# A change to a kernel

A Trainium2 kernel in raw Bass. Each change is traced through the code before it is run; then its result is given, and at the end why.

## The inputs

From the reference program:

~~~python
D_MODEL = 1024
BATCH = 1
SEQ = 256
DEPTH = 1
MEM_LEN = 256
D_MIX = D_MODEL
D_RWKV = D_MIX // 2
D_CONV = D_MIX - D_RWKV
RWKV_HEAD = 64
RWKV_HEADS = D_RWKV // RWKV_HEAD
CONV_WIDTH = 31
DECAY_LORA = 64
AAA_LORA = 64
MV_LORA = 32
GATE_LORA = 128
XA_HEADS = 4
XA_HEAD_DIM = D_MODEL // XA_HEADS
D_FF = -(-8 * D_MODEL // (3 * 256)) * 256
RMS_EPS = 1e-6
LN_EPS = 1e-5
GN_EPS = 64e-5
DECAY_SCALE = math.exp(-0.5)
N_RWKV_COLS = 3 * D_RWKV + DECAY_LORA + AAA_LORA + GATE_LORA
N_IN_FIRST = 2 * D_CONV + N_RWKV_COLS
N_IN_REST = N_IN_FIRST + MV_LORA
DEPTH_2 = 2
N_MIXERS = 2
N_A_LAYERS = (DEPTH_2 + N_MIXERS - 1) // N_MIXERS
N_B_LAYERS = DEPTH_2 // N_MIXERS
ATTN_HEAD_DIM = 128
ATTN_HEADS = D_MODEL // ATTN_HEAD_DIM
MOBA_BLOCK = 256
MOBA_TOPK = 3
Q_CHUNK = 128
ROPE_THETA = 10000.0
SSM_EXPAND = 2
SSM_D_INNER = SSM_EXPAND * D_MODEL
SSM_HEAD_DIM = 64
SSM_HEADS = SSM_D_INNER // SSM_HEAD_DIM
SSM_GROUPS = 8
SSM_HEADS_PER_GROUP = SSM_HEADS // SSM_GROUPS
def setup_inputs(seed=0):
    out = dict(first_inputs(seed))
    for name, value in second_inputs(seed + 1).items():
        if name != "x":
            out[name + "_2"] = value
    return out
def setup_inputs(seed=0):
    import zlib
    import numpy as np
    out = dict(_drawn_inputs(seed))
    spreads = {}
    factors = {'conv_ln_b': 3.551,
     'k_k': 7.281,
     'lnx_b': 4.956,
     'ffn1_norm_2': 3.38,
     'ffn2_norm_2': 3.835,
     'attn_q_norm_2': 8.0,
     'attn_k_norm_2': 8.0,
     'ssm_conv_b_2': 4.496,
     'ssm_norm_2': 8.103}
    for name, (base, spread) in spreads.items():
        noise = np.random.default_rng([zlib.crc32(name.encode()), seed]).standard_normal(out[name].shape)
        drawn = base * np.exp(spread * noise) if base else spread * noise
        out[name] = __import__('jax').numpy.asarray(drawn.astype(out[name].dtype))
    for name, factor in factors.items():
        out[name] = (out[name] * factor).astype(out[name].dtype)
    return out
~~~

## The kernel

This version passes the check below. Parts that the changes do not touch are left out, as marked.

~~~python
import math
from collections import namedtuple
from contextlib import ExitStack
import concourse.bass as bass
from concourse import mybir
F32 = mybir.dt.float32
F32R = mybir.dt.float32r
I32 = mybir.dt.int32
ALU = mybir.AluOpType
ACT = mybir.ActivationFunctionType
AX = mybir.AxisListType
P = 128
T = 256
TT = T // P
D = 1024
KC = D // P
# ... lines 17 to 21 left out
G = 8
# ... lines 23 to 34 left out
NSLOTS = _n
PCOLS = [("gain", 80), ("ssm_norm", 16), ("mu", 14), ("w0", 4), ("a0", 4), ("k_k", 4), ("k_a", 4), ("r_k", 4),
         ("lnx_g", 4), ("lnx_b", 4), ("conv_w", 124), ("conv_b", 4), ("ln_g", 4), ("ln_b", 4),
         ("sconv_w", 128), ("sconv_b", 32), ("wa_up", 512), ("g_up", 512), ("w_dt", 256)]
# ... lines 39 to 45 stand in the diff
        out[name] = (at, width)
        at += width
    return out, at
PAT, NP_ = offsets(PCOLS)
RAT, NR_ = offsets(PROWS)
CAT, NC_ = offsets(CCOLS)
def build_program(nc, W, cols, rows, post_gains, consts, x_in, mem_in, pos_in, out):
    with ExitStack() as ctx:
        def sb(name, words, dt=F32):
            return ctx.enter_context(nc.sbuf_tensor(name, [P, words], dt))
        def sem(name):
            return ctx.enter_context(nc.semaphore(name))
        raw = sb("raw_weights", R * 2048)[:].rearrange("p (h n) -> p h n", n=1024)
        w_hi = sb("w_hi", H * 1024, F32R)[:].rearrange("p (h n) -> p h n", n=1024)
# ... lines 60 to 67 stand in the diff
        sg_t = sb("silu_gate", 1024)
        sg = sg_t[:].rearrange("p (q n) -> p q n", q=2)
        post_gain = sb("post_gain", D)
        ptab = sb("ptab", NP_)
        rtab = sb("rtab", NR_)
        ctab = sb("ctab", NC_)
        small = sb("small", 1400)
# ... lines 75 to 84 stand in the diff
            return ptab[:, at:at + n]
        def row(name):
            at, w = RAT[name]
            return rtab[:, at:at + w]
        def cn(name, i=0, n=None):
            at, w = CAT[name]
            n = w if n is None else n
            return ctab[:, at + i:at + i + n]
        ident = cn("ident")
        used_small = [0]
        def sm(n):
            used_small[0] += n
            assert used_small[0] <= 1400
            return small[:, used_small[0] - n:used_small[0]]
        ssq, ms, std, rstd = sm(4), sm(2), sm(2), sm(2)
        warm = sm(1)
        yssq, yms, ystd, yrstd = sm(4), sm(2), sm(2), sm(2)
        def region(at, words):
            assert at + words <= ARENA, (at, words)
            return arena[:, at:at + words]
        o = 0
        pin_r = region(o, 3598); o += 3598
# ... lines 107 to 109 left out
        Q_r = region(o, 3584); o += 3584
        Q = Q_r.rearrange("p (c t) -> p c t", c=14)
        r_f, k_f, v_f = Q_r[:, 0:1024], Q_r[:, 1024:2048], Q_r[:, 2048:3072]
        conv = region(o, 1024); o += 1024
        usig = conv
        MEM = region(o, 2048).rearrange("p (t d) -> p t d", t=TT)
        glu = region(o, 1024); o += 1024
        decay = region(o, 1024); o += 1024
        a_f = region(o, 1024); o += 1024
        g_f = region(o, 1024); o += 1024
        kk = region(o, 1024); o += 1024
        V_t = region(o, 1024).rearrange("p (t d) -> p t d", t=TT); o += 1024
        K_t = xn_t[:, 0:1024].rearrange("p (t d) -> p t d", t=TT)
        B_t = xn_t[:, 1024:2048].rearrange("p (t d) -> p t d", t=TT)
        kept = [region(o + 512 * i, 512) for i in range(8)]; o += 8 * 512
# ... lines 125 to 129 left out
        Zn = region(o, 1024).rearrange("p (q c v) -> p q c v", q=2, c=4); o += 1024
# ... lines 131 to 134 left out
        tmp = region(o, 1024); o += 1024
# ... lines 136 to 139 left out
        YF = YF_r.rearrange("p (c t) -> p c t", c=KC)
        qT = region(0, 2048).rearrange("p (c t) -> p c t", c=KC)
        kT2 = region(2048, 2048).rearrange("p (c t) -> p c t", c=KC)
        v2 = region(4096, 2048).rearrange("p (t d) -> p t d", t=TT)
        q_r = region(6144, 2048)
        k_r = region(8192, 2048)
        kmT = region(14336, 2048).rearrange("p (c t) -> p c t", c=KC)
        vm = region(16384, 2048).rearrange("p (t d) -> p t d", t=TT)
        prob = region(10240, 2048).rearrange("p (s m) -> p s m", s=8)
        probT = region(12288, 2048).rearrange("p (h k t) -> p h k t", h=4, k=2)
        rt1 = region(14336, 2048)
        rt2 = region(16384, 2048)
        o = 0
        xsT_r = region(o, 4096); o += 4096
        xsT = xsT_r.rearrange("p (c t) -> p c t", c=16)
        y_s = xsT_r.rearrange("p (t d) -> p t d", t=TT)
        bcT = region(o, 4096).rearrange("p (c t) -> p c t", c=16); o += 4096
        xtok_r = region(o, 4096); o += 4096
# ... lines 158 to 164 stand in the diff
        xdt = region(o, 512).rearrange("p (q n) -> p q n", q=2); o += 512
        xdec = region(o, 512).rearrange("p (q n) -> p q n", q=2); o += 512
        stT = region(o, 512).rearrange("p (q n) -> p q n", q=2); o += 512
        dx = region(o, 512).rearrange("p (q n) -> p q n", q=2); o += 512
        junk = region(o, 256); o += 256
        posf, trig, turns = sm(TT), sm(256), sm(256)
        nmax, psum_, rsum = sm(8), sm(8), sm(8)
# ... lines 172 to 183 stand in the diff
                 "kmT_ready vm_ready kkraw_ready kksq_ready kksum_done kkmax_ready bonus_in bonus_sum_done "
                 "ab_ready tok_done tok_ready gram_done gram_ready invq_done invq_ready invx_done inv_ready "
                 "ru_done ru_ready u_done u_ready z_done z_ready yc_done yc_ready ynvar_ready ynstd_ready "
# ... lines 187 to 190 left out
                 "ang_ready trig_ready dt_done dt_abs dt_exp dt_ln aneg dta_ready acs_done acs_ready decay2_done "
                 "conv4_ready xbc_ready z_ready2 sT_done sT_ready g_cb g_lt g_w g_y g_st g_stready g_xdt g_xdec "
                 "g_yev ys_sq ys_ms ys_std ysn_ready ysT_done ysT_ready").split()
        S = namedtuple("Signals", NAMES)(*[sem(n) for n in NAMES])
# ... lines 195 to 197 left out
        def ffn_half(f, kind, b):
            at = {"G": 3 * b - 1 if b else 0, "U": 3 * b if b else 1, "D": 3 * b + 4 if b < NB - 1 else 32}[kind]
# ... lines 200 to 203 left out
        def _(pool):
            tt = nc.gpsimd.tensor_tensor
            c16 = lambda ap: ap.rearrange("p (s t) -> p s t", s=16)
            for k in range(3):
                if k:
                    pool.wait_ge(S.gain_read, k)
                else:
                    pool.wait_ge(S.pin_ready, 1)
                pool.dma_start(post_gain[:], post_gains[k:k + 1, :].broadcast_to([P, D])).then_inc(S.gain_loaded, 16)
                if k == 0:
                    for n in range(7):
# ... lines 215 to 220 left out
                        tt(tshift.rearrange("p (c t) -> p c t", c=2), pin[:, n % 4, :, 0:T], pin[:, n % 4, :, 1:T + 1],
                            ALU.subtract).then_inc(S.diff_ready, 1)
# ... lines 223 to 257 left out
            for n in range(2 * G):
# ... lines 259 to 271 left out
                tt(r4(dx[:, b, :]), r4(xtok[:, t, gs]), b4(row("d_skip")[:, 4 * g:4 * g + 4]), ALU.mult)\
                    .then_inc(S.g_dx, 1)
# ... lines 274 to 278 left out
        def _(sp):
# ... lines 280 to 291 left out
            sp.wait_ge(S.x_part, 36)
# ... lines 293 to 295 left out
        def _(pe):
            mm = nc.tensor.matmul
# ... lines 298 to 307 left out
            def products(out, lhs, rhs, start, stop):
                mm(out, lhs[0], rhs[0], start=start, stop=False)
                mm(out, lhs[0], rhs[1], start=False, stop=False)
                return mm(out, lhs[1], rhs[0], start=False, stop=stop)
            def feat_half(n, bank, j, i=0, normed=None):
                pe.wait_ge(S.lo_ready, LOOP * i + n + 1)
                for c in range(KC):
                    if normed is not None and c % 2 == 0:
                        pe.wait_ge(S.hT_ready, 8 * normed + c + 2)
                    cs = slice(c * P, (c + 1) * P)
# ... lines 318 to 323 left out
            def rows_half(n, hi, lo, bank, start, stop, i=0, last_of_x=False):
                pe.wait_ge(S.lo_ready, LOOP * i + n + 1)
                for t in range(TT):
                    ts = slice(t * P, (t + 1) * P)
# ... lines 328 to 331 left out
                    if last_of_x and t == 0:
                        last.then_inc(S.y_first, 1)
# ... lines 334 to 484 left out
            for g in range(NCK):
# ... lines 486 to 505 left out
                if g < NCK - 1:
                    for c in range(4):
                        cs = slice(c * P, (c + 1) * P)
# ... lines 509 to 560 left out
            pe.wait_ge(S.x_part, 4)
# ... lines 562 to 580 left out
            for q, src in enumerate((q_r, k_r)):
# ... lines 582 to 587 left out
                for h in range(8):
                    for t in range(TT):
                        at = h % 2 * T + t * P
                        last = nc.tensor.transpose(PS[:, 4 + h // 2, at:at + P], s3[:, t, h * P:(h + 1) * P], ident)
# ... lines 592 to 594 left out
            pe.wait_ge(S.rounded_ready, 1)
# ... lines 596 to 604 left out
            norm(8)
            for n in range(16):
                bank = [4, 5, 6, 7][n % 4]
                if n >= 4:
# ... lines 609 to 627 stand in the diff
                        pe.wait_ge(S.xbc_ready, 32)
                    else:
                        pe.wait_ge(S.sT_ready, n - 3)
                    for q in range(4):
                        if n < 8:
                            src = xsT[:, n % 4 * 4 + q, n // 4 * P:(n // 4 + 1) * P]
                        else:
                            src = bcT[:, (n - 8) * 4 + q, 0:P]
                        last = nc.tensor.transpose(PS[:, 4 + n % 4, q * P:(q + 1) * P], src, ident)
                    last.then_inc(S.sT_done, 1)
            pe.wait_ge(S.acs_ready, 1)
            rows_matrix("z", 0)
            to_tokens(range(4))
            pe.wait_ge(S.z_ready2, 4)
            rows_matrix("z", 0, first=4)
# ... lines 643 to 660 stand in the diff
                g, t, b = n // 2, n % 2, n % 2
                if t == 0:
                    pe.wait_ge(S.g_xdec, g + 1)
                    if g >= 1:
                        pe.wait_ge(S.g_stready, g)
                    mm(PS[:, 6, 0:256], Btok[:, g, :], xdec[:, g % 2, :], start=True, stop=True).then_inc(S.g_st, 1)
                else:
# ... lines 668 to 670 left out
                    mm(PS[:, 7, 0:256], bcT[:, 8 + g, P:T], stT[:, g % 2, :], start=True, stop=True)
# ... lines 672 to 675 left out
                for r in range(4):
                    last = mm(PS[:, 4 + b, r * 64:(r + 1) * 64], Wd[:, b, r, :], xdt[:, b, r * 64:(r + 1) * 64],
# ... lines 678 to 680 left out
            for n in range(2 * G):
                if n + 1 < 2 * G:
                    front(n + 1)
                back(n)
            def out_transposes(n):
                pe.wait_ge(S.ysn_ready, 2 * n + 2)
                for j in range(2):
                    for t in range(TT):
                        c = 2 * n + j
                        last = nc.tensor.transpose(PS[:, n % 4, j * T + t * P:j * T + (t + 1) * P],
                                                   y_s[:, t, c * P:(c + 1) * P], ident)
# ... lines 692 to 694 left out
            for n in range(8):
                pe.wait_ge(S.ysT_ready, 2 * n + 2)
                for j in range(2):
                    c = (2 * n + j) % KC
                    rows_half(2 * (FIRST["ssm_out"] + n) + j, h_hi[:, c, :], h_lo[:, c, :], 4, n == 0 and j == 0,
# ... lines 700 to 705 left out
        def _(act):
            A = nc.scalar.activation
            cursor = [0]
            def split(last, i=0):
                while cursor[0] <= min(last, 2 * NSLOTS - 1):
# ... lines 711 to 715 left out
                    A(w_hi[:, n % H, :], raw[:, n % (2 * R), :], ACT.Copy).then_inc(S.hi_ready, 1)
# ... lines 717 to 722 left out
            def stats(k, src=X, parts=0):
                for t in range(TT):
                    for h in range(2):
                        hs = slice(h * 512, (h + 1) * 512)
                        if parts:
                            act.wait_ge(S.x_part, 4 * (parts - 1) + 2 * t + h + 1)
# ... lines 729 to 740 left out
            def ysquare(k, bank, name, slot):
                for t in range(TT):
                    if t:
                        done(act, name, slot)
                    else:
                        act.wait_ge(S.y_first, k + 1)
# ... lines 747 to 791 left out
            act.dma_start(ctab[:], consts).then_inc(S.consts_loaded, 16)
            act.dma_start(ptab[:], cols).then_inc(S.params_loaded, 16)
            act.dma_start(rtab[:], rows.broadcast_to([P, NR_])).then_inc(S.rows_loaded, 16)
            act.dma_start(pos_i[:], pos_in).then_inc(S.pos_loaded, 16)
            act.wait_ge(S.warm_ready, 1)
# ... lines 797 to 804 left out
            for n in range(11):
# ... lines 806 to 811 left out
                elif n < 9:
                    A(glu[:, (n - 7) * 512:(n - 6) * 512], PS[:, n % 4, :], ACT.Copy).then_inc(S.pin_ready, 1)
# ... lines 814 to 836 left out
                if n == 4:
                    act.wait_ge(S.g_done, 1)
                    A(g_f, PS[:, 6:8, :].rearrange("p a b -> p (a b)"), ACT.Copy).then_inc(S.g_ready, 1)
# ... lines 840 to 844 left out
            for i, (bank, dst, t) in enumerate(((0, V_t, 0), (1, V_t, 1), (2, K_t, 0), (3, K_t, 1),
                                                (6, B_t, 0), (7, B_t, 1))):
                if i % 2 == 0:
                    A(dst[:, t, :], PS[:, bank, :], ACT.Copy).then_inc(S.tok_ready, 1)
            act.wait_ge(S.ang_ready, 1)
            A(trig, trig, ACT.Sin).then_inc(S.trig_ready, 1)
            for lv in range(5):
                for t in range(TT):
                    act.wait_ge(S.invq_done, 2 * lv + t + 1)
                    A(Qis[t], PS[:, 3 * t, :], ACT.Copy).then_inc(S.invq_ready, 1)
            for g in range(NCK):
                t, cp = g // 2, 64 * (g % 2)
                act.wait_ge(S.ru_done, g + 1)
                A(RU[cp:cp + 64, :], PS[cp:cp + 64, 0, :], ACT.Copy).then_inc(S.ru_ready, 1)
                act.wait_ge(S.u_done, g + 1)
                A(U[cp:cp + 64, :], PS[cp:cp + 64, 1, :], ACT.Copy).then_inc(S.u_ready, 1)
                act.wait_ge(S.yc_done, g + 1)
                A(Y[cp:cp + 64, t, :], PS[cp:cp + 64, 2, :], ACT.Copy).then_inc(S.yc_ready, 1)
# ... lines 863 to 865 left out
            for c in range(4):
                A(YF[:, c, :], PS[:, 6 + c // 2, c % 2 * T:(c % 2 + 1) * T], ACT.Silu, bias=pc("ln_b", c),
                  scale=pc("ln_g", c)).then_inc(S.convY_ready, 1)
            act.wait_ge(S.convY_ready, 4)
            A(h_hi[:, 0:4, :], YF[:, 0:4, :], ACT.Copy).then_inc(S.yf_hi, 1)
# ... lines 871 to 873 left out
            for n in range(2):
                cs = slice(4 + 2 * n, 6 + 2 * n)
                act.wait_ge(S.yT_ready, n + 1)
                A(h_hi[:, cs, :], YF[:, cs, :], ACT.Copy).then_inc(S.yf_hi, 1)
# ... lines 878 to 892 left out
            for b in range(4):
                A(vm[:, b // 2, b % 2 * 512:(b % 2 + 1) * 512], PS[:, b, :], ACT.Copy).then_inc(S.vm_ready, 1)
            to_h(2)
            for n in range(4):
                when_done("wq", n)
                A(qT[:, 2 * n:2 * n + 2, :], PS[:, n, :].rearrange("p (c t) -> p c t", c=2), ACT.Copy)\
                    .then_inc(S.qT_ready, 1)
            attention(0, 1.0 / 16, False)
            def outputs(a, first, banks):
                for n in range(banks):
                    act.wait_ge(S.o_done, [0, 4, 6][a] + n + 1)
                    A(h_hi[:, first + 2 * n:first + 2 * n + 2, :], PS[:, n, :].rearrange("p (c t) -> p c t", c=2),
                      ACT.Copy).then_inc(S.o_hi, 1)
# ... lines 906 to 915 left out
            for q, (dst, bank) in enumerate(((q_r, 0), (k_r, 4))):
                when_done("qk"[q], 3)
                for b in range(4):
                    A(dst[:, b * 512:(b + 1) * 512], PS[:, bank + b, :], ACT.Copy).then_inc(S.qk_evac, 1)
# ... lines 920 to 924 left out
            for b in range(4):
                A(v2[:, b // 2, b % 2 * 512:(b % 2 + 1) * 512], PS[:, b, :], ACT.Copy).then_inc(S.v_ready, 1)
            split(2 * FIRST["attn_o"] + 3)
            for q, dst in enumerate((qT, kT2)):
                act.wait_ge(S.qkT_done, q + 1)
                for n in range(4):
                    A(dst[:, 2 * n:2 * n + 2, :], PS[:, 4 + n, :].rearrange("p (c t) -> p c t", c=2), ACT.Copy)\
# ... lines 932 to 946 left out
            for n in range(16):
                when_done("xbc", n)
                if n >= 4:
                    act.wait_ge(S.xbc_ready, 2 * n - 6)
                for j in range(2):
# ... lines 952 to 958 stand in the diff
                    A(aexp, row("a_log"), ACT.Exp).then_inc(S.aneg, 1)
                    act.wait_ge(S.dt_exp, 1)
                    A(dte, dte, ACT.Ln, bias=1.0).then_inc(S.dt_ln, 1)
# ... lines 962 to 971 left out
            def tokens_in(ns):
                for n in ns:
# ... lines 974 to 976 left out
                    else:
                        dst = Btok[:, (n - 8) * 4:(n - 7) * 4, :].rearrange("p g n -> p (g n)")
                    A(dst, PS[:, 4 + n % 4, :], ACT.Copy).then_inc(S.sT_ready, 1)
# ... lines 980 to 985 stand in the diff
            A(eacs, nacs[:, 32:64], ACT.Exp, scale=-1.0).then_inc(S.decay2_done, 1)
            def gated_square(n):
                g, t = n // 2, n % 2
# ... lines 989 to 993 left out
            for n in range(2 * G):
# ... lines 995 to 1003 left out
                if t == 0:
# ... lines 1005 to 1007 left out
                    A(stT[:, g % 2, :], PS[:, 6, 0:256], ACT.Copy).then_inc(S.g_stready, 1)
# ... lines 1009 to 1012 left out
                if n == G + 3:
                    act.wait_ge(S.ys_ms, 1)
                    A(ysstd[:, 0:G], ysms[:, 0:G], ACT.Sqrt).then_inc(S.ys_std, 1)
            for n in range(2 * G - 3, 2 * G):
                gated_square(n)
            split(2 * FIRST["ssm_out"] + 3)
            for c in range(16):
                if c == KC:
                    act.wait_ge(S.ys_ms, 2)
                    A(ysstd[:, G:2 * G], ysms[:, G:2 * G], ACT.Sqrt).then_inc(S.ys_std, 1)
                act.wait_ge(S.ysT_done, c // 2 + 1)
                if c >= KC:
                    split(2 * FIRST["ssm_out"] + c - KC + 4)
                    act.wait_ge(S.half_done, 2 * FIRST["ssm_out"] + c - KC + 1)
                A(h_hi[:, c % KC, :], PS[:, c // 2 % 4, c % 2 * T:(c % 2 + 1) * T], ACT.Copy,
                  scale=pc("ssm_norm", c)).then_inc(S.ysT_hi, 1)
# ... lines 1029 to 1033 left out
        def _(dve):
            v = nc.vector
            steps = [0]
            def step(ins):
                steps[0] += 1
                ins.then_inc(S.dve_step, 1)
                dve.wait_ge(S.dve_step, steps[0])
            cursor = [0]
            def split(last, i=0):
                while cursor[0] <= min(last, 2 * NSLOTS - 1):
                    n = cursor[0]
                    dve.wait_ge(S.hi_ready, LOOP * i + n + 1)
                    v.tensor_tensor(w_lo[:, n % H, :], raw[:, n % (2 * R), :], w_hi[:, n % H, :].bitcast(F32),
                                    ALU.subtract).then_inc(S.lo_ready, 1)
# ... lines 1048 to 1072 left out
            def ynorm(k, bank):
# ... lines 1074 to 1078 left out
                dve.wait_ge(S.gain_loaded, 16 * (k + 1))
# ... lines 1080 to 1084 left out
                for n, (t, hs, b) in enumerate(parts):
                    if n < 3:
                        nxt = scaled(*parts[n + 1])
                        if n == 2:
                            nxt.then_inc(S.gain_read, 1)
                    v.tensor_tensor(X[:, t, hs], X[:, t, hs], xn[:, t, hs], ALU.add).then_inc(S.x_part, 1)
                    dve.wait_ge(S.x_part, 4 * k + n + 1)
            residuals = [0]
            def residual(bank, factor, name, slot):
# ... lines 1094 to 1097 left out
                dve.wait_ge(S.y_first, first_of_n + 1)
                for t in range(TT):
                    if t:
                        done(dve, name, slot)
                    for h in range(2):
                        hs = slice(h * 512, (h + 1) * 512)
                        v.scalar_tensor_tensor(X[:, t, hs], PS[:, bank + 2 * t + h, :], factor, X[:, t, hs],
                                               ALU.mult, ALU.add).then_inc(S.x_part, 1)
                split(2 * (FIRST[name] + slot) + 3)
            def ffn(f):
                def hidden(b, i=0, ii=0):
# ... lines 1109 to 1116 left out
                    v.tensor_tensor(g_lo[:, b % 2, :, :].rearrange("p j t -> p (j t)"), sg[:, b % 2, :],
                                    g_hi[:, b % 2, :, :].rearrange("p j t -> p (j t)").bitcast(F32),
                                    ALU.subtract).then_inc(S.act_ready, 1)
# ... lines 1120 to 1160 left out
            v.memset(warm, 1.0).then_inc(S.warm_ready, 1)
            stats(0)
            split(1)
            dve.wait_ge(S.params_loaded, 16)
# ... lines 1165 to 1172 stand in the diff
                dve.wait_ge(S.diff_ready, 1 + n)
                c = [12, 4, 6, 0, 2, 8, 10][n]
                for j in range(2):
                    last = v.scalar_tensor_tensor(Q[:, c + j, :], tshift[:, j * T:(j + 1) * T], pc("mu", c + j),
# ... lines 1177 to 1189 left out
            for c in range(4):
                last = v.tensor_scalar(tmpb[:, c * T:(c + 1) * T], a_f[:, c * T:(c + 1) * T], -1.0, pc("k_a", c),
# ... lines 1192 to 1195 left out
            for c in range(4):
                cs = slice(c * T, (c + 1) * T)
                last = v.scalar_tensor_tensor(tmpb[:, cs], r_f[:, cs], pc("r_k", c), k_f[:, cs], ALU.mult, ALU.mult)
            last.then_inc(S.bonus_in, 1)
            dve.wait_ge(S.decay_ready, 2)
            for q in range(16):
                last = v.tensor_tensor_scan(Pc[:, q, 1:65], decay[:, q * 64:(q + 1) * 64], cn("zeros"), 1.0,
                                            ALU.mult, ALU.add)
            last.then_inc(S.scan_done, 1)
            for q in range(16):
                qs = slice(q * 64, (q + 1) * 64)
                last = v.tensor_tensor_scan(invP[:, qs], invP[:, qs], cn("zeros"), 1.0, ALU.mult, ALU.add)
# ... lines 1208 to 1238 left out
                    last = v.tensor_scalar(tr[:, s, t, :], cn("inv_freq"), posf[:, t:t + 1], None, ALU.mult)
# ... lines 1240 to 1254 left out
            def tap_steps(n):
                if len(taps) == 124:
                    dve.wait_ge(S.glu_ready, 1)
                for _ in range(min(n, len(taps))):
                    back, c = taps.pop(0)
                    cs = slice(c * T, (c + 1) * T)
# ... lines 1261 to 1271 left out
            for t in range(TT):
# ... lines 1273 to 1278 left out
                v.tensor_tensor(heads(XiT), grams(0, 256), m24(cn("off1T")), ALU.mult)
                v.tensor_tensor(heads(MT), grams(2, 0), m24(cn("s_lt_t")), ALU.mult)
                v.tensor_tensor(heads(RKT), grams(2, 256), m24(cn("s_le_t")), ALU.mult)
                v.tensor_tensor(heads(RBT), grams(6, 0), m24(cn("s_le_t")), ALU.mult).then_inc(S.gram_ready, 1)
                dve.wait_ge(S.gram_ready, t + 1)
                v.tensor_tensor(h8(XiT), h8(XiT), b8(cn("eye64")), ALU.add)
                step(v.tensor_tensor(h8(Xi), h8(NL), b8(cn("off", 0, 64)), ALU.mult))
                v.tensor_tensor(h8(Xi), h8(Xi), b8(cn("eye64")), ALU.add)
                v.tensor_tensor(h8(Loff), h8(NL), b8(cn("off", 64, 64)), ALU.mult).then_inc(S.inv_ready, 1)
            for lv in range(5):
                for t in range(TT):
# ... lines 1290 to 1295 left out
                        last = v.tensor_tensor(h8(Loff), h8(NL), b8(cn("off", (lv + 2) * 64, 64)), ALU.mult)
                    last.then_inc(S.inv_ready, 1)
                    tap_steps(8)
                    if lv == 0 and t == 0:
                        for c in range(4):
                            cs = slice(c * T, (c + 1) * T)
# ... lines 1302 to 1311 left out
            def head_stats(t):
                ts, sq = slice(8 * t, 8 * t + 8), sqr[:, t * 512:(t + 1) * 512].rearrange("p (h d) -> p h d", h=8)
# ... lines 1314 to 1330 left out
            for t in range(TT):
                v.tensor_scalar(tmp[:, t * 512:(t + 1) * 512], PS[:, 4 + t, :], bag[:, 2 * t:2 * t + 1],
                                crstd[:, t:t + 1], ALU.subtract, ALU.mult).then_inc(S.cn_ready, 1)
            def yf_low(n):
                cs = [slice(0, 4), slice(4, 6), slice(6, 8)][n]
# ... lines 1336 to 1367 left out
            def outputs(a, first, banks):
                for n in range(banks):
                    dve.wait_ge(S.o_hi, [0, 4, 6][a] + n + 1)
                    cs = slice(first + 2 * n, first + 2 * n + 2)
                    v.tensor_tensor(h_lo[:, cs, :], PS[:, n, :].rearrange("p (c t) -> p c t", c=2),
                                    h_hi[:, cs, :].bitcast(F32), ALU.subtract).then_inc(S.o_ready, 1)
# ... lines 1374 to 1387 left out
            for q in range(2):
                when_done("qk"[q], 3)
                dve.wait_ge(S.qk_sq, q + 1)
                qs = slice(q * 16, (q + 1) * 16)
                step(v.tensor_reduce(qkms[:, qs], hd(rt1), AX.X, ALU.add))
                v.tensor_scalar(qkms[:, qs], qkms[:, qs], 1.0 / 128, 1e-6, ALU.mult, ALU.add).then_inc(S.qk_ms, 1)
            for q, (src, gain) in enumerate(((q_r, "q_gain"), (k_r, "k_gain"))):
                split(2 * FIRST["v"] + 3 + q)
                dve.wait_ge(S.qk_std, q + 1)
                qs = slice(q * 16, (q + 1) * 16)
                step(v.reciprocal(qkr[:, qs], qkstd[:, qs]))
                step(v.tensor_tensor(hd(src), hd(src), qkr[:, qs].unsqueeze(2).broadcast_to([P, 16, 128]), ALU.mult))
                v.tensor_tensor(hd(src), hd(src), row(gain).unsqueeze(1).broadcast_to([P, 16, 128]), ALU.mult)\
# ... lines 1401 to 1404 left out
                for t in range(TT):
                    cos = tr[:, 1, t, :].unsqueeze(1).broadcast_to([P, 8, 64])
# ... lines 1407 to 1412 left out
                v.tensor_tensor(hs_(src, 0), hs_(rt1, 0), hs_(rt2, 0), ALU.subtract)
# ... lines 1414 to 1423 left out
            norm(7, ("ffn2", 32))
            ffn(3)
            residual(0, 0.5, "ffn3", 32)
# ... lines 1427 to 1445 stand in the diff
                    step(v.tensor_scalar(nacs, PS[:, 2, 0:64], -1.0, None, ALU.mult))
                    v.tensor_tensor(dec0, nacs[:, 0:32], PS[:, 2, 64:96], ALU.add).then_inc(S.acs_ready, 1)
                if c % 2 == 0:
                    when_done("xbc", c // 2)
                dve.wait_ge(S.conv1_ready, c // 2 * 2 + 2)
                ps = PS[:, 4 + c // 2 % 4, c % 2 * T:(c % 2 + 1) * T]
                dst = ctmp[:, c // 2 % 4, c % 2 * T:(c % 2 + 1) * T]
                for back in (1, 2):
                    step(v.scalar_tensor_tensor(dst[:, back:T], ps[:, 0:T - back], pc("sconv_w", (3 - back) * 32 + c),
# ... lines 1455 to 1464 stand in the diff
            r4 = lambda ap: ap.rearrange("p (r d) -> p r d", r=4)
            b4 = lambda ap: ap.unsqueeze(2).broadcast_to([P, 4, 64])
            def finish(n):
                g, t, b = n // 2, n % 2, n % 2
                gs = slice(g * 256, (g + 1) * 256)
                y = y_s[:, t, gs]
                dve.wait_ge(S.g_y, n + 1)
                dve.wait_ge(S.g_dx, n + 1)
# ... lines 1473 to 1478 left out
            def group_means(half):
                dve.wait_ge(S.ys_sq, G * (half + 1))
                ms_ = ysms[:, G * half:G * (half + 1)]
                v.tensor_scalar(ms_, ms_, 1.0 / 256, 1e-6, ALU.mult, ALU.add).then_inc(S.ys_ms, 1)
            def group_scales(half):
                dve.wait_ge(S.ys_std, half + 1)
                step(v.reciprocal(ysr[:, G * half:G * (half + 1)], ysstd[:, G * half:G * (half + 1)]))
                for n in range(G * half, G * (half + 1)):
                    y = y_s[:, n % 2, n // 2 * 256:(n // 2 + 1) * 256]
                    v.tensor_scalar(y, y, ysr[:, n:n + 1], None, ALU.mult).then_inc(S.ysn_ready, 1)
            for n in range(2 * G):
# ... lines 1490 to 1493 left out
                v.tensor_tensor(Wd[:, b, :, :], LT[:, b, :, :], PS[:, 2 + b, 0:P].unsqueeze(1).broadcast_to([P, 4, P]),
# ... lines 1495 to 1499 left out
                if n == G + 3:
                    group_means(0)
                if n == G + 4:
                    group_scales(0)
            finish(2 * G - 1)
            split(2 * FIRST["ssm_out"] + 3)
            for c in range(16):
                if c == KC:
                    group_means(1)
                    group_scales(1)
                if c >= KC:
                    split(2 * FIRST["ssm_out"] + c - KC + 4)
                dve.wait_ge(S.ysT_hi, c // 2 * 2 + 2)
                v.scalar_tensor_tensor(h_lo[:, c % KC, :], PS[:, c // 2 % 4, c % 2 * T:(c % 2 + 1) * T],
                                       pc("ssm_norm", c), h_hi[:, c % KC, :].bitcast(F32), ALU.mult, ALU.subtract)\
# ... lines 1515 to 1519 left out
def constants():
    import numpy as np
    c = np.zeros((P, NC_), np.float32)
    def put(name, value):
        at, width = CAT[name]
        c[:, at:at + width] = np.asarray(value, np.float32).reshape(P, width)
    i, j = np.arange(P)[:, None], np.arange(P)[None, :]
    s, t = i % CK, np.arange(CK)[None, :]
    put("ident", i == j)
    put("pair", i // HD == j // HD)
    put("ones", np.ones((P, P)))
    put("upper", i <= j)
    put("future", np.where(j < i, -1e30, 0.0))
    put("s_lt_t", s < t)
    put("s_le_t", s <= t)
    put("eye64", s == t)
    def off(a, b, m):
# ... lines 1537 to 1542 stand in the diff
    import numpy as np
    import concourse.bacc as bacc
    from concourse.bass_utils import run_bass_kernel_spmd
    a = {name: np.asarray(value) for name, value in inputs.items()}
    def feat(w):
        n = w.shape[1] // 256
        return w.reshape(KC, P, n, 2, P).transpose(2, 1, 3, 0, 4).reshape(n, P, 2048)
# ... lines 1550 to 1552 left out
    def ffn(gate, up, down):
# ... lines 1554 to 1557 left out
        return np.stack(order + [d[NB - 1]])
    wi = a["w_in_first"]
    w_in = np.concatenate([wi[:, D + 1536:], wi[:, D + 512:D + 1024], wi[:, D:D + 512], wi[:, D + 1024:D + 1536],
# ... lines 1561 to 1564 left out
    parts = {"w_in": feat(w_in), "km": feat(wkv[:, :D]), "vm": rows(wkv[:, D:]), "w_out": rows(a["w_out"][0]),
# ... lines 1566 to 1569 left out
             "z": np.concatenate([rows(win2[:, :1024]), rows(win2[:, 1024:2048])]), "ssm_out": rows(a["ssm_w_out_2"][0]), "ffn4": ffn2(2, 1)}
    W = np.concatenate([parts[name] for name, _ in STREAM])
# ... lines 1572 to 1577 left out
    wa = np.concatenate([a["w_up"][0], a["a_up"][0]], 0)
    wdt = win2[:, 6144:].reshape(KC, P, 32).transpose(1, 0, 2).reshape(P, 256)
    values = {"gain": col(np.concatenate(gains)), "ssm_norm": col(a["ssm_norm_2"][0]), "mu": col(a["mu_first"]),
# ... lines 1581 to 1584 left out
              "sconv_b": col(a["ssm_conv_b_2"][0]), "wa_up": wa, "g_up": a["g_up"][0], "w_dt": wdt}
    cols = np.ascontiguousarray(np.concatenate([values[n] for n, _ in PCOLS], 1))
    rvals = {"q_gain": a["attn_q_norm_2"][0], "k_gain": a["attn_k_norm_2"][0],
             "dt_bias": a["ssm_dt_bias_2"][0], "a_log": a["ssm_a_log_2"][0], "d_skip": a["ssm_d_2"][0]}
    rws = np.concatenate([rvals[n] for n, _ in PROWS])[None, :]
    arrays = {"W": W, "cols": cols, "rows": rws, "post_gains": np.ascontiguousarray(g[1::2]), "consts": constants(),
              "x": np.ascontiguousarray(a["x"][0]),
              "mem": np.ascontiguousarray(a["mem"][0]),
              "pos": np.ascontiguousarray(a["positions_2"][0].reshape(TT, P).T.astype(np.int32))}
# ... lines 1594 to 1599 left out
~~~

## The check

Each version is built for the chip and then run in the instruction-level simulator with its race detector on. The run must end, and the outputs must be finite and agree with the reference within bounds. A version can fail by a data race, a semaphore race, a deadlock, NaN or inf, wrong values, a read of memory that it has not written, or a refusal by the build. The simulator fills memory that was never written with NaN and refuses most reads of bytes that still belong to an earlier tile. The race detector takes semaphore waits and drains, with what follows from them, as order. Queue order serves between TensorE's matmuls and transposes, except in the row-tile case below; on another engine it does not order a compute instruction's write after an earlier compute instruction's read, whatever the distance. It also counts as data races, when nothing orders them, two engines on one PSUM bank and 32-partition quadrant, reads included; two matmuls from different row tiles of one tiling mode into one bank and quadrant; and two Pool instructions in which different Q7 cores both read or both write the same 16 partitions, the cores being counted from each operand's start partition. A wait on an engine's compute instruction covers its earlier compute instructions. Most reads of SBUF or PSUM bytes last written under another tensor's name are refused, padding included.

## Change 1, to the kernel above

~~~diff
--- before.py
+++ after.py
@@ -39,7 +39,7 @@
 PROWS = [("q_gain", 128), ("k_gain", 128), ("dt_bias", 32), ("a_log", 32),
          ("d_skip", 32)]
 CCOLS = [("ident", 128), ("pair", 128), ("ones", 128), ("upper", 128), ("future", 128),
-         ("s_lt_t", 64), ("s_le_t", 64), ("eye64", 64), ("off1T", 64), ("off", 384), ("inv_freq", 64), ("zeros", 64)]
+         ("s_lt_t", 64), ("s_le_t", 64), ("eye64", 64), ("off1T", 64), ("off", 384), ("inv_freq", 64), ("zeros", 64), ("rmask", 4), ("gsel", 8)]
 def offsets(table):
     at, out = 0, {}
     for name, width in table:
@@ -60,8 +60,12 @@
         w_lo = sb("w_lo", H * 1024, F32R)[:].rearrange("p (h n) -> p h n", n=1024)
         h_hi = sb("h_hi", KC * T, F32R)[:].rearrange("p (c t) -> p c t", c=KC)
         h_lo = sb("h_lo", KC * T, F32R)[:].rearrange("p (c t) -> p c t", c=KC)
-        g_hi = sb("g_hi", 1024, F32R)[:].rearrange("p (q j t) -> p q j t", q=2, j=2)
-        g_lo = sb("g_lo", 1024, F32R)[:].rearrange("p (q j t) -> p q j t", q=2, j=2)
+        g_hi_t, g_lo_t = sb("g_hi", 1024, F32R), sb("g_lo", 1024, F32R)
+        g_hi = g_hi_t[:].rearrange("p (q j t) -> p q j t", q=2, j=2)
+        g_lo = g_lo_t[:].rearrange("p (q j t) -> p q j t", q=2, j=2)
+        wdt_hi, wdt_lo = g_hi_t[:, 0:256], g_hi_t[:, 256:512]
+        acs_hi, gsel = g_hi_t[0:64, 512:768], g_hi_t[0:64, 768:776]
+        acs_mov = g_lo_t[0:64, :].rearrange("p (t r l) -> p t r l", t=TT, r=4)
         X = sb("x_resid", TT * D)[:].rearrange("p (t d) -> p t d", t=TT)
         xn_t = sb("x_normed", TT * D)
         xn = xn_t[:].rearrange("p (t d) -> p t d", t=TT)
@@ -75,10 +79,8 @@
         pos_i = sb("pos_i", TT, I32)
         ARENA = 20500
         arena = sb("arena", ARENA)
-        rounded = sb("rounded", 512, F32R)
-        ident_r, future_r, upper_r = [rounded[:, i * P:(i + 1) * P] for i in range(3)]
-        dta_hi = rounded[:, 384:448].rearrange("p (t h) -> p t h", t=TT)
-        dta_lo = rounded[:, 448:512].rearrange("p (t h) -> p t h", t=TT)
+        rounded = sb("rounded", 256, F32R)
+        ident_r, future_r = rounded[:, 0:P], rounded[:, P:2 * P]
         PS = ctx.enter_context(nc.psum_tensor("PS", [P, 8, 512], F32))
         def pc(name, i=0, n=1):
             at = PAT[name][0] + i
@@ -158,7 +160,9 @@
         xtok = xtok_r.rearrange("p (t d) -> p t d", t=TT)
         z_r = region(o, 4096); o += 4096
         z_s = z_r.rearrange("p (t d) -> p t d", t=TT)
-        Btok = region(o, 1024).rearrange("p (g n) -> p g n", g=G); o += 1024
+        Btok_r = region(o, 1024); o += 1024
+        Btok = Btok_r.rearrange("p (g n) -> p g n", g=G)
+        dtT, acs_parts = Btok_r[0:32, 0:T], Btok_r[0:64, T:2 * T]
         ctmp = xn_t[:].rearrange("p (q n) -> p q n", q=4)
         LT = xn_t[:, 0:1024].rearrange("p (q r l) -> p q r l", q=2, r=4)
         Wd = xn_t[:, 1024:2048].rearrange("p (q r l) -> p q r l", q=2, r=4)
@@ -172,12 +176,13 @@
         qkms, qkstd, qkr = sm(32), sm(32), sm(32)
         dta_r, dt_, dte, aexp = sm(64), sm(64), sm(64), sm(32)
         dta = dta_r.rearrange("p (t h) -> p t h", t=TT)
+        dta2 = sm(128).rearrange("p (t h) -> p t h", t=TT)
         nacs, dec0, eacs = sm(64), sm(32), sm(32)
         cvar, cstd, crstd, bst, bag = sm(2), sm(2), sm(2), sm(12), sm(4)
         ymean, ynvar, ynstd, ynrstd = sm(16), sm(16), sm(16), sm(16)
         ysms, ysstd, ysr = sm(16), sm(16), sm(16)
         NAMES = ("half_done hi_ready lo_ready hT_hi g_mult g_hi_ready yf_ready yf_hi o_hi o_ready ysT_hi "
-                 "conv1_ready rounded_ready warm_ready x_part y_first g_dx dsplit_hi gain_loaded gain_read "
+                 "conv1_ready rounded_ready warm_ready x_part y_first g_dx wdt_hi_ready wdt_ready dtT_done dtT_ready acsT_done acs_hi_ready gsel_ready acs_mov_ready gain_loaded gain_read "
                  "params_loaded x_loaded mem_loaded pos_loaded out_stored dve_step ssq_ready ms_ready "
                  "std_ready xn_ready xT_ready hT_ready silu_ready act_ready yssq_ready yms_ready ystd_ready "
                  "pad_ready pin_ready glu_ready q_mixed lora_ready wa_done g_done decay_ready a_ready g_ready "
@@ -609,19 +614,25 @@
                     pe.wait_ge(S.conv4_ready, 2 * (n - 3))
                 feat_slot(2 * (FIRST["xbc"] + n), bank, 0, None if n else 8)
                 if n == 0:
+                    pe.wait_ge(S.wdt_ready, 1)
+                    for c in range(KC):
+                        cs = slice(c * 32, (c + 1) * 32)
+                        last = products(PS[0:32, 3, 0:T], (wdt_hi[:, cs], wdt_lo[:, cs]), (h_hi[:, c, :], h_lo[:, c, :]),
+                                        c == 0, c == KC - 1)
+                    last.then_inc(S.dtT_done, 1)
+                if n == 1:
+                    pe.wait_ge(S.dtT_ready, 1)
                     for t in range(TT):
-                        for c in range(KC):
-                            ts = slice(t * P, (t + 1) * P)
-                            mm(PS[:, t, 0:32], h_hi[:, c, ts].bitcast(F32), pc("w_dt", c * 32, 32), start=c == 0,
-                               stop=False)
-                            last = mm(PS[:, t, 0:32], h_lo[:, c, ts].bitcast(F32), pc("w_dt", c * 32, 32), start=False,
-                                      stop=c == KC - 1)
+                        last = nc.tensor.transpose(PS[:, t, 0:32], dtT[:, t * P:(t + 1) * P], ident[0:32, 0:32])
                     last.then_inc(S.dt_done, 1)
                 if n == 5:
                     pe.wait_ge(S.dta_ready, 1)
                     for t in range(TT):
                         mm(PS[:, 2, t * 32:(t + 1) * 32], cn("upper"), dta[:, t, :], start=True, stop=True)
                     mm(PS[:, 2, 64:96], cn("ones"), dta[:, 0, :], start=True, stop=True).then_inc(S.acs_done, 1)
+                    for t in range(TT):
+                        last = mm(PS[0:64, 3, t * P:(t + 1) * P], dta2[:, t, :], cn("upper"), start=True, stop=True)
+                    last.then_inc(S.acsT_done, 1)
             def to_tokens(ns):
                 for n in ns:
                     if n < 4:
@@ -643,18 +654,15 @@
             to_tokens(range(4, 10))
             pe.wait_ge(S.z_ready2, 8)
             pe.wait_ge(S.sT_ready, 10)
-            pe.wait_ge(S.dsplit_hi, 2)
+            pe.wait_ge(S.acs_mov_ready, 2)
+            pe.wait_ge(S.gsel_ready, 1)
             def front(n):
                 g, t, b = n // 2, n % 2, n % 2
                 if n >= 2:
                     pe.wait_ge(S.g_lt, n - 1)
                     pe.wait_ge(S.g_w, n - 1)
                 mm(PS[:, b, :], ident_r, future_r.unsqueeze(1).broadcast_to([P, 4, P]), start=True, stop=False)
-                for r in range(4):
-                    h = 4 * g + r
-                    for part in (dta_hi, dta_lo):
-                        mm(PS[:, b, r * P:(r + 1) * P], part[:, t, h:h + 1].broadcast_to([P, P]), upper_r,
-                           start=False, stop=r == 3 and part is dta_lo)
+                mm(PS[:, b, :], gsel[:, g:g + 1].broadcast_to([64, P]), acs_mov[:, t, :, :], start=False, stop=True)
                 mm(PS[:, 2 + b, 0:P], bcT[:, g, t * P:(t + 1) * P], bcT[:, 8 + g, t * P:(t + 1) * P],
                    start=True, stop=True).then_inc(S.g_cb, 1)
             def back(n):
@@ -952,7 +960,15 @@
                     c = 2 * n + j
                     A(ctmp[:, n % 4, j * T:(j + 1) * T], PS[:, 4 + n % 4, j * T:(j + 1) * T], ACT.Identity,
                       bias=pc("sconv_b", c), scale=pc("sconv_w", 3 * 32 + c)).then_inc(S.conv1_ready, 1)
-                if n == 1:
+                if n == 0:
+                    A(wdt_hi, pc("w_dt", 0, 256), ACT.Copy).then_inc(S.wdt_hi_ready, 1)
+                    act.wait_ge(S.dtT_done, 1)
+                    A(dtT, PS[0:32, 3, 0:T], ACT.Copy).then_inc(S.dtT_ready, 1)
+                if n == 6:
+                    act.wait_ge(S.acsT_done, 1)
+                    A(acs_hi, PS[0:64, 3, 0:T], ACT.Copy).then_inc(S.acs_hi_ready, 1)
+                    A(gsel, ctab[0:64, CAT["gsel"][0]:CAT["gsel"][0] + 8], ACT.Copy).then_inc(S.gsel_ready, 1)
+                if n == 2:
                     act.wait_ge(S.dt_abs, 1)
                     A(dte, dte, ACT.Exp, scale=-1.0).then_inc(S.dt_exp, 1)
                     act.wait_ge(S.rows_loaded, 16)
@@ -980,6 +996,7 @@
             z_gate(0)
             tokens_in(range(4))
             z_gate(1)
+            act.wait_ge(S.acs_mov_ready, 2)
             tokens_in(range(4, 10))
             act.wait_ge(S.acs_ready, 1)
             A(dec0, dec0, ACT.Exp).then_inc(S.decay2_done, 1)
@@ -1165,8 +1182,7 @@
             to_h(0)
             split(3)
             v.tensor_copy(ident_r, ident)
-            v.tensor_copy(future_r, cn("future"))
-            v.tensor_copy(upper_r, cn("upper")).then_inc(S.rounded_ready, 1)
+            v.tensor_copy(future_r, cn("future")).then_inc(S.rounded_ready, 1)
             v.memset(pin_r[:, 0:2056].rearrange("p (c t) -> p c t", c=8)[:, :, 0:1], 0.0).then_inc(S.pad_ready, 1)
             def shift(n):
                 split(2 * n + 4)
@@ -1427,19 +1443,25 @@
             norm(8, ("ffn3", 32))
             for c in range(32):
                 if c == 2:
+                    dve.wait_ge(S.wdt_hi_ready, 1)
+                    v.tensor_tensor(wdt_lo, pc("w_dt", 0, 256), wdt_hi.bitcast(F32), ALU.subtract).then_inc(S.wdt_ready, 1)
+                if c == 4:
                     dve.wait_ge(S.dt_done, 1)
                     for t in range(TT):
                         last = v.tensor_tensor(dt_[:, t * 32:(t + 1) * 32], PS[:, t, 0:32], row("dt_bias"), ALU.add)
                     step(last)
                     step(v.tensor_scalar(dte, dt_, -1.0, None, ALU.mult))
                     v.tensor_tensor(dte, dte, dt_, ALU.max).then_inc(S.dt_abs, 1)
-                if c == 6:
+                if c == 8:
                     dve.wait_ge(S.dt_ln, 1)
                     step(v.scalar_tensor_tensor(dt_, dt_, 0.0, dte, ALU.max, ALU.add))
                     dve.wait_ge(S.aneg, 1)
                     for t in range(TT):
                         last = v.scalar_tensor_tensor(dta[:, t, :], dt_[:, t * 32:(t + 1) * 32], -1.0, aexp, ALU.mult,
                                                       ALU.mult)
+                    step(last)
+                    for q in range(2):
+                        last = v.tensor_copy(dta2[:, :, q * 32:(q + 1) * 32], dta)
                     last.then_inc(S.dta_ready, 1)
                 if c == 14:
                     dve.wait_ge(S.acs_done, 1)
@@ -1455,10 +1477,13 @@
                                                 dst[:, back:T], ALU.mult, ALU.add))
                 v.scalar_tensor_tensor(dst[:, 3:T], ps[:, 0:T - 3], pc("sconv_w", c), dst[:, 3:T], ALU.mult,
                                        ALU.add).then_inc(S.conv4_ready, 1)
-            dve.wait_ge(S.dta_ready, 1)
-            v.tensor_copy(dta_hi, dta).then_inc(S.dsplit_hi, 1)
-            dve.wait_ge(S.dsplit_hi, 1)
-            v.tensor_tensor(dta_lo, dta, dta_hi.bitcast(F32), ALU.subtract).then_inc(S.dsplit_hi, 1)
+            dve.wait_ge(S.acs_hi_ready, 1)
+            v.tensor_copy(acs_parts[0:32, :], acs_hi[0:32, :].bitcast(F32))
+            step(v.tensor_tensor(acs_parts[32:64, :], PS[32:64, 3, 0:T], acs_hi[32:64, :].bitcast(F32), ALU.subtract))
+            for t in range(TT):
+                v.tensor_tensor(acs_mov[:, t, :, :], acs_parts[:, t * P:(t + 1) * P].unsqueeze(1).broadcast_to([64, 4, P]),
+                                ctab[0:64, CAT["rmask"][0]:CAT["rmask"][0] + 4].unsqueeze(2).broadcast_to([64, 4, P]),
+                                ALU.mult).then_inc(S.acs_mov_ready, 1)
             split(2 * (FIRST["z"] + 8) - 1)
             dve.wait_ge(S.sT_ready, 10)
             dve.wait_ge(S.decay2_done, 2)
@@ -1537,6 +1562,9 @@
         return (a > b) & (a // (2 * m) == b // (2 * m)) & (a // m != b // m)
     put("off1T", off(t, s, 1))
     put("off", np.stack([off(s, t, 2 ** lv) for lv in range(6)], 1))
+    head = (np.arange(P) % 32)[:, None]
+    put("rmask", (head % 4 == np.arange(4)[None, :]) & (np.arange(P)[:, None] < 64))
+    put("gsel", (head // 4 == np.arange(8)[None, :]) & (np.arange(P)[:, None] < 64))
     put("inv_freq", np.broadcast_to(np.float32(10000.0) ** (-np.arange(64, dtype=np.float32) / np.float32(64)), (P, 64)))
     return c
 def kernel(**inputs):
~~~

### Trace

1. The hunks, in order.
- `CCOLS` gains `rmask` (4) and `gsel` (8).
- `g_hi`/`g_lo` stay views, now of the named tensors `g_hi_t`/`g_lo_t`. `wdt_hi`, `wdt_lo`, `acs_hi` and `gsel` lie over `g_hi_t`; `acs_mov` lies over `g_lo_t[0:64]`.
- `rounded` shrinks to 256 words.
- `dtT` and `acs_parts` lie over `Btok_r`.
- `dta2` (128 words of `small`) and the new semaphores appear; `dsplit_hi` goes.
- PE: products into bank 3 at n=0, transposes into banks 0 and 1 at n=1, `acsT` into bank 3 at n=5. `front` now uses one `gsel` by `acs_mov` matmul.
- ACT: new blocks at n=0 and n=6, the exp block moved to n=2, a wait before `tokens_in(range(4, 10))`.
- DVE: `upper_r` copy dropped, new block at c=2, others moved to c=4 and c=8, and an `acs_parts`/`acs_mov` block after the c loop.
- `constants` fills the two new tables.

2. Space in `small`. Printed allocations: 10+1+10=21, 2+256+256 gives 535, 24 gives 559, 96 gives 655, 224 gives 879, `dta2` gives 1007, 128 gives 1135, 22 gives 1157, 64 gives 1221 and 48 gives 1269. That is under 1400. `ctab` grows by 12 words while `rounded` gives back 256.

3. Is the arithmetic preserved? `acsT` computes out[h,l] = sum_k dta2[k,h]*upper[k,l], the cumulative sum, on partitions 0-31 and again on 32-63. `acs_parts` holds the rounded value in 0:32 and the remainder in 32:64. `rmask` keeps head%4==r and `gsel` keeps head//4==g, so `front` for g=3, r=2 adds partitions 14 and 46: head 14, high plus low. This equals the removed sum over `dta_hi` and `dta_lo`. For dt, the three products give w_dt.T @ h, and the transpose returns [128,32]. Values agree.

4. Operands. `acs_mov[:, t, :, :]` is [64,4,128], 512 columns, one bank. `gsel[:, g:g+1]` broadcast is [64,128]. All F32R operands are produced by ACT or DVE writes into F32R tensors. `PS[32:64,3,0:T]`, `acs_hi[32:64]` and `acs_parts[32:64]` start in the same quadrant, with only one PSUM input. Legal.

5. Does n=0 deadlock? PE finishes feat_slot 0 and waits `wdt_ready`. ACT at n=0 emits both conv1 instructions, then `wdt_hi_ready`, then waits `dtT_done`. DVE does c=0 and 1 (conv1_ready 2), then at c=2 waits `wdt_hi_ready` and gives `wdt_ready`. PE then gives `dtT_done`. No cycle.

6. The middle of the loop. PE n=1 waits `dtT_ready`, given by ACT n=0, and gives `dt_done`. DVE c=4 gives `dt_abs`; ACT n=2 gives `dt_ln`. DVE c=8 needs conv1_ready only to 8 beforehand (ACT n=3) and gives `dta_ready`. PE n=5 waits `dta_ready` after conv4_ready 4. ACT n=6 then takes `acsT_done`. `step(last)` separates the `dta` write from the `dta2` copies. This chain advances.

7. Overlays. `g_hi_t` was read by the ffn3 matmuls. ACT writes `wdt_hi` only after `when_done("xbc", 0)`, which is later on PE. `dtT` is rewritten by Btok token block 8 after `sT_done`, later on PE than the transposes. `acs_parts` columns are covered by `act.wait_ge(S.acs_mov_ready, 2)`. DVE reaches that increment needing only `acs_hi_ready`, before its z split, so `z_gate(1)` does not close a cycle.

8. Bank 3, first use. PE writes `PS[0:32, 3, 0:T]` after all hT_ready of norm 8, so the ffn3 residual reads are past. ACT reads it before `dtT_ready`; PE n=1 waited on that, and PE writes bank 3 again only at n=5. Closed.

9. Bank 3, second use. PE n=5 writes `PS[0:64, 3, ...]`. Readers are ACT at n=6 and DVE after all 32 trips: `step(v.tensor_tensor(acs_parts[32:64, :], PS[32:64, 3, 0:T], ...))`. What writes bank 3 next? PE runs `pe.wait_ge(S.acs_ready, 1)` then `rows_matrix("z", 0)`. z must carry 256 tokens by 1024 columns per pass, the bank+2t+h pattern of `residual`, so banks 0-3, with `to_tokens` holding 4-7. The first z half, at t=1, h=1, starts bank 3.

10. Is ACT's read ordered before that? PE n=15 waits conv4_ready 24; DVE c=23 needs conv1_ready 24, given by ACT n=11, after n=6. Yes.

11. Is DVE's read ordered? `acs_ready` comes at c=14, before it. The conv4_ready 24 wait covers DVE to c=23, also before it. The waits on `acs_mov_ready` stand only before `front`, after both z passes. The one remaining gate is `lo_ready` for z half 0, awaited in `rows_half`.

12. When does DVE give that `lo_ready`? The c loop prints no split, although PE needs xbc weights throughout, so the splitting sits in `when_done`, whose lines are left out. The printed splits run ahead: `residual` splits to 2*(slot)+3, the next slot, `shift(n)` to 2n+4, and the ssm_out loop four halves ahead. With +3 at xbc slot 15, the limit is 2*FIRST["z"]+1, so z halves 0 and 1 become ready at c=30, two conv chains ahead of the bank 3 read. Only a `when_done` with no look-ahead would hold z half 0 behind the `acs` block, through `split(2 * (FIRST["z"] + 8) - 1)`.

13. What this means on the machine. At c=30 DVE waits for xbc slot 15 to be done, so PE is then free to enter z, while DVE still has eight conv instructions plus the copy before reading bank 3. The Trainium skill on PSUM says two engines on one bank and quadrant at once collide, and to guard by bank. Here the partitions 32-63 values would also be overwritten by z.

14. Weighing. Constants, shapes, overlays and the wait chains close. The open place is PE's z matmul into bank 3 against DVE's late `PS[32:64, 3, 0:T]` read, whose only possible guard is the unseen split distance, and the printed pattern points to look-ahead. The forecast is a data race on PSUM bank 3, met before any wrong value reaches an output.

Verdict before the run: it fails with a data race (chance of passing: 20 in 100).

### Result

The version failed with a data race.

~~~text
PsumBankConflict: PSUM bank conflict (core 0): DVE READ(PS) and the earlier PE WRITE(PS) both use PSUM bank 3, partitions 32-63, and nothing orders them: the earlier instruction is PE instruction #8846 and engine DVE is only synchronized with PE instructions through #8823.
Prior Instruction I-6854 :  PE Matmult out=[dt.float32@PS_set+1536:[[4096, 128], [1, 512]]] in=[dt.float32r@w_lo_set+3584:[[4096, 128], [1, 512]], dt.float32r@h_hi_set+384:[[2048, 128], [1, 128]]] start_tensor_calc=False stop_tensor_calc=False tile_size=(128, 128) tile_position=(0, 0) 
Current Instruction I-12279 : DVE TensorTensor out=[dt.float32@arena_set+672640:[[20500, 32], [1, 256]]] in=[dt.float32@PS_set+132608:[[4096, 32], [1, 256]], dt.float32@g_hi_set+33280:[[1024, 32], [1, 256]]] op=AluOpType.subtract  update:S[dve_step]++1
~~~

## Trying a fix

Steps 11 to 13 found this fault: the DVE READ is the subtraction from `PS[32:64, 3, 0:T]`, the PE WRITE is a 512-column matmul into bank 3, likely in the first z pass, and PE #8846 lies past DVE's synchronization through #8823. PE needs a wait for that read before z.

~~~diff
--- before.py
+++ after.py
@@ -648,4 +648,5 @@
                     last.then_inc(S.sT_done, 1)
             pe.wait_ge(S.acs_ready, 1)
+            pe.wait_ge(S.acs_mov_ready, 2)
             rows_matrix("z", 0)
             to_tokens(range(4))
@@ -655,5 +656,4 @@
             pe.wait_ge(S.z_ready2, 8)
             pe.wait_ge(S.sT_ready, 10)
-            pe.wait_ge(S.acs_mov_ready, 2)
             pe.wait_ge(S.gsel_ready, 1)
             def front(n):
~~~

The `acs_mov` products follow `step` on the bank 3 subtraction, so count 2 places that read before every z matmul and still covers `front`. DVE reaches both increments needing only xbc results and `acs_hi_ready`, never z, and ACT's `z_gate(0)` comes after its xbc loop, so no cycle should form. No storage changes. The remaining risk is a hidden fault in the later 64-partition `front` matmul or in the Btok overlay; the printed waits make either unlikely. Chance of passing: 84 in 100.

The patched version passed the check.

The run confirms that the new wait orders the bank 3 read before z (not run on a chip). It cures the fault and keeps the whole change. It gives up z matmuls beside the tail of DVE's conv loop and the `acs_mov` products; count 1 would cover the read. The forecast's "needing only xbc results and `acs_hi_ready`" is false: the c loop also waits for `wdt_hi_ready`, `dt_done`, `dt_ln`, `aneg` and `acs_done`.

## Why change 1 failed

The rule that decides is the check's: accesses by two engines to one PSUM bank and quadrant need an order, reads included. Before the change, DVE read dt from banks 0 and 1 and the sums from bank 2, all before it gave `acs_ready` at c=14, and PE waits for that before z. The new late read of bank 3 falls outside that wait. A chip could be harmed: the Trainium skill's PSUM page gives `PSUM_COLLISION` and wrong reads for overlapping accesses, and z data could replace the sums.

The trace in hindsight. The forecast was right, by the real cause. Steps 9 and 11 decided it: z's t=1, h=1 output is bank 3, and no printed PE wait covers the DVE read.

Step 13 is false in "eight conv instructions": trips c=30 and c=31 print three each, six in all. Step 11's "stand only before `front`" holds for PE; ACT also has `act.wait_ge(S.acs_mov_ready, 2)`, as step 7 quotes, and it does not gate the first z pass. Step 7's "needing only `acs_hi_ready`" is false as well: DVE must first finish the c loop, with the waits named above.

Step 12 rested on left-out lines: the split distance in `when_done`, and z following xbc in the stream. The failing run shows that PE could reach the bank 3 write without DVE's read before it; the exact distance stays unprinted. The patched version needs no such distance. The sum of 1269 in step 2 recounts correctly.

To carry over. When a change adds a late read of a PSUM bank, find the next access to that bank and quadrant by another engine, here a TensorE write, and check that what orders it covers that very read, rather than only an earlier increment of the same loop.
